# A change to a kernel

A Trainium2 kernel in raw Bass. Each change is traced through the code before it is run; then its result is given, and at the end why.

## The inputs

From the reference program:

~~~python
D_MODEL = 1024
BATCH = 1
SEQ = 128
DEPTH = 2
DEC_BATCH = 1
DEC_SEQ = 512
PAST_LEN = 128
GRID_W = 64
POS_BASE = 10000.0
N_EVEN = (DEPTH + 1) // 2
N_ODD = DEPTH // 2
N_DIR = 2
A_HEADS = 12
A_HEAD_DIM = 64
D_A = A_HEADS * A_HEAD_DIM
DECAY_LORA = 64
AAA_LORA = 64
GATE_LORA = 128
B_GROUPS = 4
B_GROUP_DIM = 64
D_B = B_GROUPS * B_GROUP_DIM
D_C = 512
CONV_WIDTH = 31
D_HEADS = 4
D_HEAD_DIM = 128
D_D = D_HEADS * D_HEAD_DIM
CHUNK = 128
N_EXPERTS = 16
D_EXPERT = 1024
EC_FACTOR = 2
RMS_EPS = 1e-6
LN_EPS = 1e-5
GN_EPS = 64e-5
kernel_name = 'hybrid_rwkv7_fnet_conformer_gmlp_ec_moe_diffusion_step'
~~~

The reference program's inputs, by name, type and shape:

~~~text
x_prompt: float32 [1, 128, 1024]
x_sample: float32 [1, 512, 1024]
state_wkv: float32 [1, 1, 2, 12, 64, 64]
c: float32 [1, 1024]
c_ctx: float32 [1024]
mod_w: float32 [2, 1024, 6144]
mod_b: float32 [2, 6144]
norm_mix: float32 [2, 1024]
norm_ffn: float32 [2, 1024]
final_norm: float32 [1024]
ev_w_in: float32 [1, 1024, 2560]
ev_w_out: float32 [1, 1024, 1024]
ev_mu_rkv: float32 [1, 3, 768]
ev_mu_wag: float32 [1, 3, 1024]
ev_w0: float32 [1, 2, 768]
ev_w1: float32 [1, 2, 1024, 64]
ev_w2: float32 [1, 2, 64, 768]
ev_a0: float32 [1, 2, 768]
ev_a1: float32 [1, 2, 1024, 64]
ev_a2: float32 [1, 2, 64, 768]
ev_g1: float32 [1, 1024, 128]
ev_g2: float32 [1, 128, 768]
ev_k_k: float32 [1, 768]
ev_k_a: float32 [1, 768]
ev_r_k: float32 [1, 12, 64]
ev_gn_w: float32 [1, 768]
ev_gn_b: float32 [1, 768]
od_w_in: float32 [1, 1024, 2048]
od_w_out: float32 [1, 1024, 1024]
od_conv_w: float32 [1, 31, 512]
od_conv_b: float32 [1, 512]
od_cln_g: float32 [1, 512]
od_cln_b: float32 [1, 512]
od_vln_g: float32 [1, 512]
od_vln_b: float32 [1, 512]
od_w_s: float32 [1, 4, 128, 128]
od_b_s: float32 [1, 4, 128]
moe_router: float32 [2, 1024, 16]
moe_router_b: float32 [2, 16]
moe_w_gate: float32 [2, 16, 1024, 1024]
moe_w_up: float32 [2, 16, 1024, 1024]
moe_w_down: float32 [2, 16, 1024, 1024]
~~~

## The kernel

This version passes the check below. Parts that the changes do not touch are left out, as marked.

~~~python
from contextlib import ExitStack, contextmanager
import numpy as np
import concourse.bass as bass
from concourse import mybir
ALU = mybir.AluOpType
ACT = mybir.ActivationFunctionType
AX = mybir.AxisListType
F32 = mybir.dt.float32
F32R = mybir.dt.float32r
U8 = mybir.dt.uint8
U32 = mybir.dt.uint32
P = 128
D = 1024
KC = D // P
NS, NP = 512, 128
T = NS + NP
NT = T // P
ST = NS // P
SEGS = ((0, 0, NS), (1, NS, T))
HP = 6
HD = 64
E = 16
CAPS, CAPP = 2 * NS // E, 2 * NP // E
CAP = CAPS + CAPP
# ... lines 25 to 44 left out
def bcast(ap, axis, n):
    ap = ap.unsqueeze(axis)
    shape = list(ap.shape)
    shape[axis] = n
    return ap.broadcast_to(shape)
def build(nc, t):
    ctx = ExitStack()
    with ctx:
        def sb(name, shape, dt=F32):
            return ctx.enter_context(nc.sbuf_tensor(name, shape, dt))
        lasting, passing = {}, {}
        scope = []
        def sem(name):
            if name.startswith(("slab", "act_done", "dve_done", "pool_done", "sp_done", "pe_done", "swdma")):
                if name not in lasting:
                    lasting[name] = ctx.enter_context(nc.semaphore(name))
                return lasting[name]
            if name not in passing:
                passing[name] = scope[-1].enter_context(nc.semaphore(name))
            return passing[name]
# ... lines 65 to 76 left out
        mod = sb("mod", [P, 2, 6, KC, 2])
        gain = sb("gain", [P, 4, KC, 2])
# ... lines 79 to 82 left out
        tokstat = sb("tokstat", [P, 2, NT])
        route_bias = sb("route_bias", [P, NT, E])
        work = {}
        ps = ctx.enter_context(nc.psum_tensor("ps", [P, 8, 512], F32))
        psf = ps[:, :, :].rearrange("p b n -> p (b n)")
        def pair(q):
            return psf[:, q * 1024:q * 1024 + T]
# ... lines 90 to 141 left out
        def route_add(pe, i, w, src, seg, start=False, stop=False):
# ... lines 143 to 184 left out
        def keep_busy(pe, bank, n):
            for _ in range(n):
                pe.matmul(ps[:, bank, 0:P], ident, ident, start=True, stop=True)
# ... lines 188 to 193 left out
        class Carve:
            def __init__(self, at=0):
                self.at = at
                self.area, self.size = work["area"], work["size"]
            def __call__(self, *shape, parts=P):
                n = int(np.prod(shape))
                ap = self.area[0:parts, self.at:self.at + n]
                self.at += n
                assert self.at <= self.size, self.at
                if len(shape) == 1:
                    return ap
                names = "abcde"[:len(shape)]
                kw = {names[i]: shape[i] for i in range(1, len(shape))}
                return ap.rearrange(f"p ({' '.join(names)}) -> p {' '.join(names)}", **kw)
        ident = C("ident")
        for name in [f"slab{n}" for n in range(8)] + ["slab_free"] + ["act_done", "dve_done", "pool_done", "sp_done", "pe_done"]:
            sem(name)
        act_done, dve_done, pool_done, sp_done = (sem(e + "_done") for e in ("act", "dve", "pool", "sp"))
        @contextmanager
        def mixer_memory(layer):
            with ExitStack() as mem:
# ... lines 215 to 218 left out
                size = 32416
                area = mem.enter_context(nc.sbuf_tensor(f"wk_{layer}", [P, size], F32))
                work.update(area=area, size=size, mix=mix, lora=lora, tables=tables, m8=m8)
# ... lines 222 to 242 stand in the diff
            act.activation(tokstat[:, 0], token_sums(q), ACT.Sqrt, bias=eps[:, 0:1]).then_inc(sem("ms_root"), 1)
# ... lines 244 to 266 left out
        def norm(l, n, prefetch=None):
# ... lines 268 to 302 left out
        def first_weights():
            cv = Carve(PAIR0[0])
            return cv(KC, 3, P), cv(2, P)
        def load_pair0(sp):
            win, w2 = first_weights()
# ... lines 308 to 318 left out
            sp.wait_ge(sem("slab_free"), 1).then_inc(sem("slab_free"), -1)
# ... lines 320 to 331 left out
            last.then_inc(sem("slab_free"), 1)
            if final:
                pe.drain().then_inc(sem("rows_ready"), 1)
        def mod_turn(pe, parts, bank=6):
# ... lines 336 to 381 left out
                    sp.sem_inc(sem("slab_free"), RING)
# ... lines 383 to 494 left out
                    def done(*names):
                        act.wait_ge(act_done, 1).then_inc(act_done, -1)
                        for name in names:
                            act.sem_inc(sem(name), 1)
# ... lines 499 to 528 left out
                    def done(n=1):
                        dve.wait_ge(dve_done, n).then_inc(dve_done, -n)
# ... lines 531 to 586 left out
        def even_heads():
# ... lines 588 to 594 left out
            win = ca(KC, 3, P)
# ... lines 596 to 604 left out
            vtok = ca(NT, P)
# ... lines 606 to 608 left out
            lw0 = ca(T)
# ... lines 610 to 614 left out
            stin = ca(2, HD)
# ... lines 616 to 625 stand in the diff
            tri = C("tri").rearrange("p (z n) -> p z n", z=2)
            lv = work["m8"]
# ... lines 628 to 642 left out
            with stage() as block:
# ... lines 644 to 663 left out
                    sp.wait_ge(sem("slab_free"), RING).then_inc(sem("slab_free"), -RING)
# ... lines 665 to 691 left out
                def _(pe):
                    HALF = ((0, HD), (HD, P))
# ... lines 694 to 952 left out
                def _(act):
                    def done(*names):
                        act.wait_ge(act_done, 1).then_inc(act_done, -1)
                        for name in names:
                            act.sem_inc(sem(name), 1)
                    def copy_raw(s, q, *names):
# ... lines 959 to 965 stand in the diff
# ... lines 966 to 1102 left out
                def _(pool):
                    pool.memset(s0, 0.0).then_inc(pool_done, 1)
                    pool.memset(gnv, 0.0).then_inc(pool_done, 1)
                    pool.wait_ge(pool_done, 2).then_inc(pool_done, -2)
# ... lines 1107 to 1113 stand in the diff
                            pool.tensor_copy(out[:, 0:NS + 1:NS], src[:, 1:NS + 2:NS]).then_inc(pool_done, 1)
                            pool.tensor_copy(out[:, NS - 1:T:NP], src[:, NS - 2:T - 1:NP]).then_inc(pool_done, 1)
# ... lines 1116 to 1126 left out
                def _(dve):
                    def done(n=1):
                        dve.wait_ge(dve_done, n).then_inc(dve_done, -n)
# ... lines 1130 to 1140 left out
                    def decay(z, lw=lw):
# ... lines 1142 to 1149 left out
                        dve.tensor_tensor(rel[:, z, :, 1:P + 1], rel[:, z, :, 1:P + 1], bcast(ctr, 2, P), ALU.subtract).then_inc(dve_done, 1)
                        dve.tensor_scalar(rel[:, z, :, 0], ctr, -1.0, None, ALU.mult).then_inc(dve_done, 1)
# ... lines 1152 to 1158 stand in the diff
                        dve.scalar_tensor_tensor(rkv[:, s], out, col("mu", s), src, ALU.mult, ALU.add).then_inc(dve_done, 1)
# ... lines 1160 to 1367 left out
        def out_proj(l):
            with stage() as block:
                @block.sync
# ... lines 1371 to 1376 stand in the diff
                        if m < 2:
                            last = out_chunk(pe, m, HP - 1, False, True)
                        else:
# ... lines 1380 to 1383 left out
                            if m == 4:
# ... lines 1385 to 1390 stand in the diff
                    sum_and_route_next(pe)
# ... lines 1392 to 1400 left out
                def _(dve):
                    fold_router(dve, l)
                    dve.wait_ge(sem("x_back"), 16).then_inc(sem("x_back"), -16)
                    for m in range(KC):
# ... lines 1405 to 1407 left out
                        for r, a, b in SEGS:
                            dve.scalar_tensor_tensor(x[:, m, a:b], pair(OUT_AT[m])[:, a:b], mod[:, l, 2, m, r:r + 1], x[:, m, a:b], ALU.mult, ALU.add).then_inc(dve_done, 1)
# ... lines 1410 to 1500 stand in the diff
                        dve.wait_ge(dve_done, n).then_inc(dve_done, -n)
# ... lines 1502 to 1512 left out
                    dve.tensor_reduce(mx, aff, AX.X, ALU.add).then_inc(dve_done, 1)
                    done()
# ... lines 1515 to 1556 stand in the diff
            XS = (xs0, xs1)
            GATE, UP, DOWN = range(3)
            MATRICES = ((GATE, 0), (UP, 0), (GATE, 1), (UP, 1), (DOWN, 0), (DOWN, 1))
            def bank_of(kind, ee):
                return 4 * ee + (0 if kind == GATE else 2)
            def across(b):
                return ps[:, b:b + 2].rearrange("p b (c s) -> p (b c) s", c=4)[:, :, 0:CAP]
            def spread(b):
                return psf[:, b * 512:b * 512 + NSP]
            def turned_hid(b):
# ... lines 1567 to 1577 stand in the diff
                            sp.wait_ge(sem("slab_free"), 1).then_inc(sem("slab_free"), -1)
                            load_raw(sp, l, i, n)
                        for n in range(RAW):
                            sp.wait_ge(sem("slab_free"), 1).then_inc(sem("slab_free"), -1)
                            load_raw(sp, l, i + 1, n)
# ... lines 1583 to 1589 stand in the diff
                @block.gpsimd
                def _(pool):
# ... lines 1592 to 1604 stand in the diff
                    pool.sem_inc(sem("ys0_free"), 1)
                    pool.sem_inc(sem("ys1_free"), 1)
                    for i in range(E // 2):
                        for ee in range(2):
# ... lines 1609 to 1614 stand in the diff
                            pool.indirect_dma_start(t["ysum"][:, :], bass.IndirectOffsetOnAxis(idx[:, e:e + 1], 0), ys[:, ee], None,
                                                    compute_op=ALU.add).then_inc(sem("swdma_y"), 16)
# ... lines 1617 to 1623 left out
                    pool.wait_ge(sem("ys1_free"), 1).then_inc(sem("ys1_free"), -1)
# ... lines 1625 to 1635 stand in the diff
                        return last
# ... lines 1637 to 1643 stand in the diff
                        return last
# ... lines 1645 to 1655 left out
                                last.then_inc(sem("slab_free"), 1)
# ... lines 1657 to 1661 left out
                        last.then_inc(sem("xs_turned"), 1)
                    def turn_hid(ee):
                        pe.wait_ge(sem("hid_ready"), 1).then_inc(sem("hid_ready"), -1)
                        for k in range(NSP // P):
                            last = pe.transpose(ps[:, 4 * ee + k // 4, (k % 4) * P:(k % 4 + 1) * P], hid[:, k * P:(k + 1) * P], ident)
# ... lines 1667 to 1673 stand in the diff
                        matrix(0, lambda: turn_xs(1))
                        pe.wait_ge(sem("y0_read"), 1).then_inc(sem("y0_read"), -1)
                        matrix(1)
                        pe.wait_ge(sem("xs_ready"), 1).then_inc(sem("xs_ready"), -1)
# ... lines 1678 to 1684 left out
                    pe.wait_ge(sem("xs_ready"), 1).then_inc(sem("xs_ready"), -1)
# ... lines 1686 to 1699 left out
                    keep_busy(pe, 0, 6)
                    sum_x(pe, 1)
# ... lines 1702 to 1711 stand in the diff
                        for q in range(2):
                            act.activation(ys[0:CAPS, ee, 512 * q:512 * q + 512], ps[64 * q:64 * q + CAPS, bank_of(DOWN, ee)], ACT.Copy).then_inc(act_done, 1)
# ... lines 1714 to 1721 left out
                    def copy_hid(ee):
                        act.wait_ge(sem("samples_turned"), 1).then_inc(sem("samples_turned"), -1)
                        act.activation(hid_slots(XS[ee])[0], turned_hid(4 * ee)[0], ACT.Copy).then_inc(sem("hT_ready"), 1)
# ... lines 1725 to 1738 stand in the diff
# ... lines 1739 to 1743 left out
# ... lines 1744 to 1752 stand in the diff
                            dve.wait_ge(dve_done, 1).then_inc(dve_done, -1)
                            for k, (a, b) in enumerate(((0, 512), (512, NSP))):
                                dve.scalar_tensor_tensor(hid[:, a:b], th[:, a:b], half[:, ee, k:k + 1], spread(bank_of(UP, ee))[:, a:b], ALU.mult, ALU.mult).then_inc(dve_done, 1)
                            dve.wait_ge(dve_done, 2).then_inc(dve_done, -2)
# ... lines 1757 to 1772 stand in the diff
                    for m in range(KC):
# ... lines 1774 to 1777 left out
# ... lines 1778 to 1802 stand in the diff
            sq = cv(2, T)
            root = cv(T)
# ... lines 1805 to 1808 left out
            B, A, V_, U = 4, 0, 12, 8
            turned = lambda q: (q + 1) % 3
            place = lambda q: pair(turned(q) if q < 3 else q)
# ... lines 1812 to 1815 left out
# ... lines 1816 to 1828 stand in the diff
# ... lines 1829 to 1835 left out
                    def tile(m, by, ready):
# ... lines 1837 to 1843 stand in the diff
                        for (a, b), s in zip(both, src):
# ... lines 1845 to 1866 left out
                    for c in range(KC):
                        pe.wait_ge(sem("h_sample"), 1).then_inc(sem("h_sample"), -1)
# ... lines 1869 to 1875 stand in the diff
                    tile(A, "dve", "tile_a")
# ... lines 1877 to 1921 left out
                    where = (2, 0, 1)
# ... lines 1923 to 2038 left out
                def _(dve):
# ... lines 2040 to 2059 left out
                    def taps(c, first, last):
                        for k in range(first, last):
                            src = xp[:, c, k:k + WO]
                            to = acc[:, c] if k % 2 == 0 else acc2
# ... lines 2064 to 2088 left out
                    def scale(dst, tag, c):
# ... lines 2090 to 2127 left out
                    for c in range(4):
# ... lines 2129 to 2134 stand in the diff
                            dve.scalar_tensor_tensor(x[:, m, a:b], place(out_place(m))[:, a:b], mod[:, 1, 2, m, r:r + 1], x[:, m, a:b], ALU.mult, ALU.add).then_inc(dve_done, 1)
# ... lines 2136 to 2157 stand in the diff
    p = np.arange(P)
# ... lines 2159 to 2195 left out
def kernel(**inputs):
# ... lines 2197 to 2229 left out
    t["hrow"] = nc.dram_tensor("hrow", (T, D), F32).ap()
    t["xsave"] = nc.dram_tensor("xsave", (D, T), F32).ap()
    t["ysum"] = nc.dram_tensor("ysum", (T, D), F32).ap()
# ... lines 2233 to 2237 left out
~~~

## The check

Each version is built for the chip and then run in the instruction-level simulator with its race detector on. The run must end, and the outputs must be finite and agree with the reference within bounds. A version can fail by a data race, a semaphore race, a deadlock, NaN or inf, wrong values, a read of memory that it has not written, or a refusal by the build. The simulator fills memory that was never written with NaN and refuses most reads of bytes that still belong to an earlier tile.

## Change 1, to the kernel above

~~~diff
--- before.py
+++ after.py
@@ -222,21 +222,26 @@
                 yield
                 work.clear()
         RAW = 6
+        raw = nc.alloc_sbuf_tensor_at("raw", [P, RAW, 4, D], F32, offset=nc.sbuf_usable_end // 32 * 32 - RAW * 4 * D * 4)
+        LOW, HIGH = 7968, 7968 + 4 * 4 * D
+        def slot(l, n):
+            return (n + 2 * l) % RAW
         @contextmanager
         def expert_memory(layer):
             with ExitStack() as mem:
                 def tile(name, shape, dt=F32):
                     work[name] = mem.enter_context(nc.sbuf_tensor(f"{name}_{layer}", shape, dt))
-                tile("raw", [P, RAW, 4, D])
                 tile("xs0", [P, KC, CAPS + 32])
                 tile("xs1", [P, KC, CAPS + 32])
                 tile("rows", [P, NT, D])
                 tile("diag", [P, 2, KC, P])
-                tile("shift", [P, 2, D])
+                tile("low", [P, 2048])
                 tile("idx", [CAP, E + 2], U32)
-                tile("pick", [48, CAPS], U32)
+                tile("pick", [80, CAPS], U32)
+                tile("idx_a", [CAPS, E], U32)
+                tile("first_wins", [CAPS, E], U8)
                 tile("val", [CAP, E + 2])
-                work.update(area=work["raw"][:, RAW - 1:].rearrange("p a c n -> p (a c n)"), size=4 * D)
+                work.update(area=work["low"], size=2048)
                 yield
                 work.clear()
         def root_rates(act, q=3):
@@ -616,10 +621,10 @@
             sout = ca(2, HD)
             stmp = ca(2, P)
             ecc = ca(2, NT)
-            raw, shf, rkv, kk = x[:, 0:2], x[:, 2:4], x[:, 4:7], x[:, 7]
+            proj, shf, rkv, kk = x[:, 0:2], x[:, 2:4], x[:, 4:7], x[:, 7]
             lw = (lw0, kk)
-            icl = (raw[:, 0], shf[:, 0])
-            ysb, yc, ysq, root, gate = raw[:, 0], raw[:, 1], lw0, rkv[:, 1], shf[:, 1]
+            icl = (proj[:, 0], shf[:, 0])
+            ysb, yc, ysq, root, gate = proj[:, 0], proj[:, 1], lw0, rkv[:, 1], shf[:, 1]
             place = (1, 0, 1)
             headones = C("headones")
             eye64 = C("eye64")
@@ -959,7 +964,7 @@
                         act.wait_ge(sem("e_ready"), 1).then_inc(sem("e_ready"), -1)
                         if s == VV:
                             act.wait_ge(sem("r_shifted"), 1).then_inc(sem("r_shifted"), -1)
-                        act.activation(raw[:, place[s]], pair(q), ACT.Copy).then_inc(act_done, 1)
+                        act.activation(proj[:, place[s]], pair(q), ACT.Copy).then_inc(act_done, 1)
                         done("raw_ready", "e_read", *names)
                     def decay_tanh(z, lw=lw, q=None):
                         if z == 0:
@@ -1107,7 +1112,7 @@
                     pool.sem_inc(sem("s0_zero"), 1)
                     with pool.Fori(0, HP) as i:
                         for s in (K, Q, VV):
-                            src, out = raw[:, place[s]], shf[:, place[s]]
+                            src, out = proj[:, place[s]], shf[:, place[s]]
                             pool.wait_ge(sem("raw_ready"), 1).then_inc(sem("raw_ready"), -1)
                             pool.tensor_tensor(out[:, 1:T - 1], src[:, 0:T - 2], src[:, 2:T], ALU.add).then_inc(pool_done, 1)
                             pool.wait_ge(pool_done, 1).then_inc(pool_done, -1)
@@ -1152,7 +1157,7 @@
                         done(2)
                         dve.sem_inc(sem("rel_ready"), 1)
                     def shift(s):
-                        src, out = raw[:, place[s]], shf[:, place[s]]
+                        src, out = proj[:, place[s]], shf[:, place[s]]
                         dve.wait_ge(sem("shf_ready"), 1).then_inc(sem("shf_ready"), -1)
                         dve.scalar_tensor_tensor(out, out, 0.5, src, ALU.mult, ALU.subtract).then_inc(dve_done, 1)
                         done()
@@ -1371,6 +1376,10 @@
                 def _(sp):
                     load_router(sp, l)
                     sp.dma_start(x[:, :, :], t["xsave"].rearrange("(c p) n -> p c n", p=P)).then_inc(sem("x_back"), 16)
+                    load_raw(sp, l, 0, 0)
+                    sp.wait_ge(sem("first_out_used"), 1).then_inc(sem("first_out_used"), -1)
+                    for n in range(1, RAW):
+                        load_raw(sp, l, 0, n)
                 @block.tensor
                 def _(pe):
                     for m in range(KC):
@@ -1385,6 +1394,8 @@
                                 sum_router(pe)
                             for c in range(KC):
                                 last = out_chunk(pe, m, c, c == 0, c == KC - 1)
+                                if m == 2 and c == 0:
+                                    last.then_inc(sem("first_out_used"), 1)
                         last.then_inc(sem("out_ready"), 1)
                         if m == KC - 2:
                             sum_and_route_first(pe)
@@ -1410,91 +1421,96 @@
                         dve.wait_ge(dve_done, 2).then_inc(dve_done, -2)
                         dve.sem_inc(sem("out_read"), 1)
                         dve.sem_inc(sem("x_ready"), 1)
-        def norm_route(l, prefetch):
+        def norm_route(l):
             idx, val, pick, hrow = work["idx"], work["val"], work["pick"], work["rows"]
-            diag, shift = work["diag"], work["shift"]
+            diag, idx_a, first_wins = work["diag"], work["idx_a"][:, :], work["first_wins"][:, :]
             cv = Carve()
+            zero = cv(D)
             aff = cv(NT, E)
             lg = cv(NT, E)
             mx = cv(NT)
             warm = cv(1)
-            left = cv(NS, parts=48)
-            vi = cv(2, CAPS, parts=48)
+            HALF_N = NS // 2
+            left = cv(2, HALF_N, parts=80)
+            vi = cv(2, CAPS, parts=80)
+            turned_vi = cv(2, CAPS, parts=80)
             m8v = vi[:, 1]
-            zero = cv(D)
+            A, B, PR = slice(0, E), slice(32, 32 + E), slice(64, 64 + E)
             with stage() as block:
                 @block.sync
                 def _(sp):
-                    prefetch(sp)
-                    sp.wait_ge(sem("zero_ready"), 1).then_inc(sem("zero_ready"), -1)
+                    if l == 1:
+                        load_raw(sp, l, 0, RAW - 2)
                     for tt in range(NT):
-                        sp.dma_start(t["ysum"][tt * P:(tt + 1) * P, :], zero).then_inc(sem("rows_out"), 16)
-                    for tt in range(NT):
-                        sp.wait_ge(sem("hrow_ready"), 1).then_inc(sem("hrow_ready"), -1)
+                        sp.wait_ge(sem("hrow_ready"), 2).then_inc(sem("hrow_ready"), -2)
                         sp.dma_start(t["hrow"][tt * P:(tt + 1) * P, :], hrow[:, tt]).then_inc(sem("rows_out"), 16)
-                    sp.wait_ge(sem("rows_out"), 32 * NT).then_inc(sem("rows_out"), -32 * NT)
                 @block.gpsimd
                 def _(pool):
-                    pool.memset(zero, 0.0).then_inc(pool_done, 1)
+                    for r in range(2):
+                        pool.tensor_tensor(diag[:, r], bcast(ident, 1, KC), bcast(gain[:, 2 * l + 1, :, r], 2, P), ALU.mult).then_inc(sem("diag_ready"), 1)
+                        if r == 0:
+                            pool.memset(left[:, 0], -1.0).then_inc(sem("left_ready"), 1)
                     pool.memset(idx[:, E:], 0).then_inc(pool_done, 1)
                     pool.memset(val[:, E:], 0.0).then_inc(pool_done, 1)
-                    pool.memset(left, -1.0).then_inc(pool_done, 1)
-                    pool.memset(vi, 0.0).then_inc(pool_done, 1)
-                    pool.wait_ge(pool_done, 5).then_inc(pool_done, -5)
-                    pool.sem_inc(sem("zero_ready"), 1)
-                    pool.sem_inc(sem("left_ready"), 1)
-                    for r in range(2):
-                        pool.tensor_tensor(diag[:, r], bcast(ident, 1, KC), bcast(gain[:, 2 * l + 1, :, r], 2, P), ALU.mult).then_inc(sem("diag_ready"), 1)
-                    pool.wait_ge(sem("shift_kept"), 4).then_inc(sem("shift_kept"), -4)
-                    for tt in range(NT):
-                        pool.wait_ge(sem("hrow_scaled"), 2).then_inc(sem("hrow_scaled"), -2)
-                        pool.tensor_tensor(hrow[:, tt], hrow[:, tt], shift[:, tt // ST], ALU.add).then_inc(sem("hrow_ready"), 1)
+                    pool.memset(zero, 0.0).then_inc(pool_done, 1)
+                    pool.wait_ge(pool_done, 3).then_inc(pool_done, -3)
+                    pool.wait_ge(sem("rows_out"), 16 * NT).then_inc(sem("rows_out"), -16 * NT)
+                    pool.wait_ge(sem("idx_ready"), 1).then_inc(sem("idx_ready"), -1)
+                    for ee in range(2):
+                        fetch_rows(pool, ee, ee)
                 @block.tensor
                 def _(pe):
-                    def turn_shift(n):
-                        for k in range(4):
-                            last = pe.matmul(ps[:, n, k * P:(k + 1) * P], bcast(mod[:, l, 3, 4 * (n % 2) + k, n // 2], 1, P), ident, start=True, stop=True)
-                        last.then_inc(sem("turned"), 1)
                     def turn_x(n):
                         tt = n // 2
-                        pe.wait_ge(sem("turned_read"), 1).then_inc(sem("turned_read"), -1)
+                        if n == 0 or n == 2 * ST:
+                            pe.wait_ge(sem("diag_ready"), 1).then_inc(sem("diag_ready"), -1)
+                        if n >= 4:
+                            pe.wait_ge(sem("turned_read"), 1).then_inc(sem("turned_read"), -1)
                         for k in range(4):
                             c = 4 * (n % 2) + k
                             last = pe.matmul(ps[:, n % 4, k * P:(k + 1) * P], x[:, c, tt * P:(tt + 1) * P], diag[:, tt // ST, c], start=True, stop=True)
                         last.then_inc(sem("turned"), 1)
-                    for n in range(4):
-                        turn_shift(n)
+                    keep_busy(pe, 4, 7)
+                    turn_x(0)
+                    turn_x(1)
                     pe.wait_ge(sem("aff_ready"), 1).then_inc(sem("aff_ready"), -1)
-                    for tt in range(ST):
-                        pe.transpose(ps[0:E, 5, tt * P:(tt + 1) * P], aff[:, tt], ident)
-                    pe.matmul(ps[32:32 + E, 6, 0:P], aff[:, ST], ident, start=True, stop=True, tile_position=(0, 32)).then_inc(sem("affT_ready"), 1)
-                    pe.wait_ge(sem("diag_ready"), 2).then_inc(sem("diag_ready"), -2)
-                    for n in range(10):
+                    for tt in range(2):
+                        last = pe.matmul(ps[B, 6, tt * P:(tt + 1) * P], aff[:, 2 + tt], ident, start=True, stop=True, tile_position=(0, 32))
+                    last.then_inc(sem("second_turned"), 1)
+                    pe.matmul(ps[PR, 4, 0:P], aff[:, ST], ident, start=True, stop=True, tile_position=(0, 64))
+                    for tt in range(2):
+                        last = pe.transpose(ps[A, 5, tt * P:(tt + 1) * P], aff[:, tt], ident)
+                    last.then_inc(sem("first_turned"), 1)
+                    for n in range(2, 2 * NT):
                         turn_x(n)
                     pe.wait_ge(sem("turned_read"), 4).then_inc(sem("turned_read"), -4)
+                    keep_busy(pe, 0, 14)
                     pe.wait_ge(sem("picked"), 1).then_inc(sem("picked"), -1)
                     for k in range(2):
-                        pe.transpose(ps[0:CAPS, 4, k * E:(k + 1) * E], vi[0:E, k], ident[0:E, 0:E])
-                        last = pe.matmul(ps[CAPS:CAP, 4, k * E:(k + 1) * E], vi[32:32 + E, k, 0:CAPP], ident[32:32 + E, 32:32 + E], start=True, stop=True, tile_position=(32, 64))
+                        pe.matmul(ps[0:CAPS, 4, k * E:(k + 1) * E], vi[A, k], ident[A, A], start=True, stop=True)
+                        pe.matmul(ps[0:CAPS, 4, (2 + k) * E:(3 + k) * E], turned_vi[B, k], ident[B, B], start=True, stop=True, tile_position=(32, 0))
+                        last = pe.matmul(ps[CAPS:CAP, 4, k * E:(k + 1) * E], vi[PR, k, 0:CAPP], ident[PR, PR], start=True, stop=True, tile_position=(64, 64))
                     last.then_inc(sem("chosen_ready"), 1)
+                    keep_busy(pe, 0, 6)
                 @block.scalar
                 def _(act):
                     act.activation(tokstat[:, 0], route_sums()[:, :, E], ACT.Sqrt, bias=eps[:, 0:1]).then_inc(sem("ms_root"), 1)
                     act.activation(warm, eps[:, 0:1], ACT.Exp)
                     act.wait_ge(sem("lg_ready"), 1).then_inc(sem("lg_ready"), -1)
                     act.activation(aff, lg, ACT.Exp).then_inc(sem("exp_done"), 1)
-                    for n in range(4):
-                        act.wait_ge(sem("turned"), 1).then_inc(sem("turned"), -1)
-                        act.activation(shift[:, n // 2, 512 * (n % 2):512 * (n % 2) + 512], ps[:, n], ACT.Copy).then_inc(act_done, 1)
+                    def kept():
                         act.wait_ge(act_done, 1).then_inc(act_done, -1)
                         act.sem_inc(sem("turned_read"), 1)
-                        act.sem_inc(sem("shift_kept"), 1)
-                    for n in range(10):
+                        act.sem_inc(sem("hrow_ready"), 1)
+                    act.wait_ge(sem("second_turned"), 1).then_inc(sem("second_turned"), -1)
+                    act.wait_ge(sem("left_ready"), 1).then_inc(sem("left_ready"), -1)
+                    act.activation(left[B, 0], ps[B, 6, 0:HALF_N], ACT.Copy).then_inc(sem("second_left"), 1)
+                    for n in range(2 * NT):
                         act.wait_ge(sem("turned"), 1).then_inc(sem("turned"), -1)
-                        act.activation(hrow[:, n // 2, 512 * (n % 2):512 * (n % 2) + 512], ps[:, n % 4], ACT.Identity, scale=tokstat[:, 1, n // 2:n // 2 + 1]).then_inc(act_done, 1)
-                        act.wait_ge(act_done, 1).then_inc(act_done, -1)
-                        act.sem_inc(sem("turned_read"), 1)
-                        act.sem_inc(sem("hrow_scaled"), 1)
+                        act.activation(hrow[:, n // 2, 512 * (n % 2):512 * (n % 2) + 512], ps[:, n % 4], ACT.Copy, scale=tokstat[:, 1, n // 2:n // 2 + 1]).then_inc(act_done, 1)
+                        if n:
+                            kept()
+                    kept()
                 @block.vector
                 def _(dve):
                     def done(n=1):
@@ -1515,42 +1531,67 @@
                     dve.reciprocal(mx, mx).then_inc(dve_done, 1)
                     done()
                     dve.tensor_tensor(aff, aff, bcast(mx, 2, E), ALU.mult).then_inc(sem("aff_ready"), 1)
-                    dve.wait_ge(sem("left_ready"), 1).then_inc(sem("left_ready"), -1)
-                    dve.wait_ge(sem("affT_ready"), 1).then_inc(sem("affT_ready"), -1)
-                    dve.tensor_copy(left[0:E], ps[0:E, 5]).then_inc(dve_done, 1)
-                    dve.tensor_copy(left[32:32 + E, 0:NP], ps[32:32 + E, 6, 0:P]).then_inc(dve_done, 1)
+                    dve.wait_ge(sem("first_turned"), 1).then_inc(sem("first_turned"), -1)
+                    dve.wait_ge(sem("second_left"), 1).then_inc(sem("second_left"), -1)
+                    dve.tensor_copy(left[A, 0], ps[A, 5, 0:HALF_N]).then_inc(dve_done, 1)
+                    dve.tensor_copy(left[PR, 0, 0:NP], ps[PR, 4, 0:NP]).then_inc(dve_done, 1)
                     done(2)
+                    def at(n):
+                        return (80 if n < CAPP // 8 else 32 + E), slice(8 * n, 8 * n + 8)
+                    def where(n):
+                        top, k = at(n)
+                        dve.max_index(pick[0:top, k], m8v[0:top, k], left[0:top, n % 2]).then_inc(dve_done, 1)
                     for n in range(CAPS // 8):
-                        top = 48 if n < CAPP // 8 else E
-                        at = slice(8 * n, 8 * n + 8)
-                        dve.max(m8v[0:top, at], left[0:top]).then_inc(dve_done, 1)
-                        done()
-                        dve.max_index(pick[0:top, at], m8v[0:top, at], left[0:top]).then_inc(dve_done, 1)
+                        top, k = at(n)
+                        dve.max(m8v[0:top, k], left[0:top, n % 2]).then_inc(sem("found"), 1)
+                        if n:
+                            where(n - 1)
+                        dve.wait_ge(sem("found"), 1).then_inc(sem("found"), -1)
                         if n < CAPS // 8 - 1:
-                            dve.match_replace(left[0:top], m8v[0:top, at], left[0:top], -1.0).then_inc(dve_done, 1)
-                            done()
-                        done()
-                    dve.tensor_copy(vi[0:E, 0], pick[0:E]).then_inc(dve_done, 1)
-                    dve.tensor_scalar(vi[32:32 + E, 0, 0:CAPP], pick[32:32 + E, 0:CAPP], float(NS), None, ALU.add).then_inc(dve_done, 1)
+                            dve.match_replace(left[0:top, (n + 1) % 2], m8v[0:top, k], left[0:top, n % 2], -1.0).then_inc(sem("without"), 1)
+                            dve.wait_ge(sem("without"), 1).then_inc(sem("without"), -1)
+                    where(CAPS // 8 - 1)
+                    done(CAPS // 8)
+                    dve.tensor_copy(vi[A, 0], pick[A]).then_inc(dve_done, 1)
+                    dve.tensor_scalar(turned_vi[B, 0], pick[B, ::-1], float(HALF_N), None, ALU.add).then_inc(dve_done, 1)
+                    dve.tensor_copy(turned_vi[B, 1], m8v[B, ::-1]).then_inc(dve_done, 1)
+                    dve.tensor_scalar(vi[PR, 0, 0:CAPP], pick[PR, 0:CAPP], float(NS), None, ALU.add).then_inc(dve_done, 1)
+                    done(4)
+                    dve.sem_inc(sem("picked"), 1)
+                    got = ps[0:CAP, 4, 0:4 * E].rearrange("p (h k e) -> p h k e", h=2, k=2)
+                    dve.wait_ge(sem("chosen_ready"), 1).then_inc(sem("chosen_ready"), -1)
+                    dve.tensor_copy(val[0:CAPS, 0:E], got[0:CAPS, 0, 1]).then_inc(dve_done, 1)
+                    dve.tensor_copy(idx[0:CAPS, 0:E], got[0:CAPS, 1, 0]).then_inc(dve_done, 1)
+                    dve.tensor_copy(idx_a, got[0:CAPS, 0, 0]).then_inc(dve_done, 1)
+                    dve.tensor_copy(idx[CAPS:CAP, 0:E], got[CAPS:CAP, 0, 0]).then_inc(dve_done, 1)
+                    dve.tensor_scalar(val[CAPS:CAP, 0:E], got[CAPS:CAP, 0, 1], 0.5, None, ALU.mult).then_inc(dve_done, 1)
+                    done(5)
+                    dve.tensor_tensor(first_wins, val[0:CAPS, 0:E], got[0:CAPS, 1, 1], ALU.is_ge).then_inc(dve_done, 1)
+                    done()
+                    dve.copy_predicated(idx[0:CAPS, 0:E], first_wins, idx_a).then_inc(dve_done, 1)
+                    dve.tensor_tensor(val[0:CAPS, 0:E], val[0:CAPS, 0:E], got[0:CAPS, 1, 1], ALU.max).then_inc(dve_done, 1)
                     done(2)
-                    dve.sem_inc(sem("picked"), 1)
-                    dve.wait_ge(sem("chosen_ready"), 1).then_inc(sem("chosen_ready"), -1)
-                    dve.tensor_copy(idx[:, 0:E], ps[0:CAP, 4, 0:E]).then_inc(dve_done, 1)
-                    dve.tensor_scalar(val[:, 0:E], ps[0:CAP, 4, E:2 * E], 0.5, None, ALU.mult).then_inc(dve_done, 1)
-                    done(2)
+                    dve.sem_inc(sem("idx_ready"), 1)
+                    dve.tensor_scalar(val[0:CAPS, 0:E], val[0:CAPS, 0:E], 0.5, None, ALU.mult).then_inc(dve_done, 1)
+                    done()
         def load_raw(sp, l, i, n):
             name, ee = (("moe_w_gate", 0), ("moe_w_up", 0), ("moe_w_gate", 1), ("moe_w_up", 1), ("moe_w_down", 0), ("moe_w_down", 1))[n // 2]
             w = t[name][l].rearrange("(q e) (k c p) n -> q e k p c n", e=2, k=2, p=P)
             src = w[i, ee, n % 2] if isinstance(i, int) else w[bass.ds(i, 1), ee, n % 2].rearrange("a p c n -> p (a c) n")
-            sp.dma_start(work["raw"][:, n % RAW], src).then_inc(sem(f"slab{n % RAW}"), 16)
+            sp.dma_start(raw[:, slot(l, n)], src).then_inc(sem(f"slab_raw{slot(l, n)}"), 16)
+        def fetched_rows():
+            return h[:, :, :].rearrange("p c n -> p (c n)")[0:CAP, 2 * D:4 * D].rearrange("p (e n) -> p e n", e=2)
+        def fetch_rows(pool, ee, e):
+            idx = work["idx"]
+            pool.indirect_dma_start(fetched_rows()[:, ee], None, t["hrow"][:, :], bass.IndirectOffsetOnAxis(idx[:, e:e + 1], 0)).then_inc(sem(f"swdma_x{ee}"), 16)
         def experts(l):
-            raw, xs0, xs1, rows, idx, val = (work[k] for k in ("raw", "xs0", "xs1", "rows", "idx", "val"))
+            xs0, xs1, rows, idx, val = (work[k] for k in ("xs0", "xs1", "rows", "idx", "val"))
             NSP = 512 + 256
             ys = rows[0:CAP, 0:2]
             hf = h[:, :, :].rearrange("p c n -> p (c n)")
             hid = hf[:, 0:NSP]
             th = hf[:, D:D + NSP]
-            xtok = hf[0:CAP, 2 * D:4 * D].rearrange("p (e n) -> p e n", e=2)
+            xtok = fetched_rows()
             half = hf[:, 4 * D:4 * D + 4].rearrange("p (e s) -> p e s", s=2)
             vals = hf[:, 4 * D + 4:4 * D + 4 + 2 * (E + 2)].rearrange("p (e s) -> p e s", s=2)
             total = rows
@@ -1567,11 +1608,15 @@
                 return ps[:, b].rearrange("p (j h t) -> p j h t", j=4, h=2), ps[:, b + 1, 0:256].rearrange("p (k g t) -> p k g t", k=2, g=4)
             def hid_slots(xs):
                 return xs[:, :, 0:CAPS].rearrange("p (h j) t -> p j h t", h=2), xs[:, :, CAPS:].rearrange("p (g k) t -> p k g t", g=4)
+            zero = Carve()(D)
             with stage() as block:
                 @block.sync
                 def _(sp):
                     sp.wait_ge(sem("first_rows"), 1).then_inc(sem("first_rows"), -1)
-                    load_raw(sp, l, 0, RAW - 1)
+                    if l == 1:
+                        load_raw(sp, l, 0, RAW - 1)
+                    for tt in range(NT):
+                        sp.dma_start(t["ysum"][tt * P:(tt + 1) * P, :], zero).then_inc(sem("swdma_zero"), 16)
                     sp.wait_ge(sem("slab_free"), 1).then_inc(sem("slab_free"), -1)
                     with sp.Fori(0, E // 2 - 1) as i:
                         for n in range(RAW, 12):
@@ -1583,7 +1628,11 @@
                     for n in range(RAW, 12):
                         sp.wait_ge(sem("slab_free"), 1).then_inc(sem("slab_free"), -1)
                         load_raw(sp, l, E // 2 - 1, n)
-                    sp.wait_ge(sem("slab_free"), RAW - 1).then_inc(sem("slab_free"), 1 - RAW)
+                    if l == 0:
+                        load_odd(sp)
+                        sp.wait_ge(sem("slab_free"), RAW - 5).then_inc(sem("slab_free"), 5 - RAW)
+                    else:
+                        sp.wait_ge(sem("slab_free"), RAW - 1).then_inc(sem("slab_free"), 1 - RAW)
                     sp.wait_ge(sem("all_added"), 1).then_inc(sem("all_added"), -1)
                     for q in range(4):
                         sp.dma_start(total[:, :, q * 256:(q + 1) * 256], t["ysum"].rearrange("(t p) n -> p t n", p=P)[:, :, q * 256:(q + 1) * 256]).then_inc(sem(f"total{q}"), 16)
@@ -1592,13 +1641,11 @@
                     fetched = [l * (E // 2 + 1) * 16] * 2
                     added = l * E * 16
                     def fetch(ee, e):
-                        pool.indirect_dma_start(xtok[:, ee], None, t["hrow"][:, :], bass.IndirectOffsetOnAxis(idx[:, e:e + 1], 0)).then_inc(sem(f"swdma_x{ee}"), 16)
+                        fetch_rows(pool, ee, e)
                     def here(ee):
                         fetched[ee] += 16
                         pool.wait_ge(sem(f"swdma_x{ee}"), fetched[ee])
                         pool.sem_inc(sem(f"xtok{ee}"), 1)
-                    fetch(0, 0)
-                    fetch(1, 1)
                     here(0)
                     here(1)
                     pool.sem_inc(sem("first_rows"), 1)
@@ -1609,6 +1656,8 @@
                             pool.wait_ge(sem(f"xtok{ee}_free"), 1).then_inc(sem(f"xtok{ee}_free"), -1)
                             fetch(ee, 2 * i + 2 + ee)
                             here(ee)
+                        if i == 0:
+                            pool.wait_ge(sem("swdma_zero"), 16 * NT).then_inc(sem("swdma_zero"), -16 * NT)
                         for ee in range(2):
                             pool.wait_ge(sem(f"ys{ee}_ready"), 1).then_inc(sem(f"ys{ee}_ready"), -1)
                             e = 2 * i + ee
@@ -1625,11 +1674,12 @@
                 @block.tensor
                 def _(pe):
                     def slab_in(m, k):
-                        pe.wait_ge(sem(f"slab{(2 * m + k) % RAW}"), 16).then_inc(sem(f"slab{(2 * m + k) % RAW}"), -16)
+                        name = f"slab_raw{slot(l, 2 * m + k)}"
+                        pe.wait_ge(sem(name), 16).then_inc(sem(name), -16)
                     def samples(m, c):
                         kind, ee = MATRICES[m]
                         for to in (0, 64):
-                            last = pe.matmul(ps[to:to + CAPS, bank_of(kind, ee)], XS[ee][:, c, 0:CAPS], raw[:, (2 * m + c // 4) % RAW, c % 4, 8 * to:8 * to + 512],
+                            last = pe.matmul(ps[to:to + CAPS, bank_of(kind, ee)], XS[ee][:, c, 0:CAPS], raw[:, slot(l, 2 * m + c // 4), c % 4, 8 * to:8 * to + 512],
                                              start=c == 0, stop=c == KC - 1, tile_position=(0, to))
                             if c == 0 and to == 0 and m % 2 == 0:
                                 last.then_inc(sem("slab_free"), 1)
@@ -1637,7 +1687,7 @@
                     def prompts(m, c):
                         kind, ee = MATRICES[m]
                         for to in range(0, P, 32):
-                            last = pe.matmul(ps[to:to + 32, bank_of(kind, ee) + 1, 0:256], XS[ee][:, c, CAPS:], raw[:, (2 * m + c // 4) % RAW, c % 4, 8 * to:8 * to + 256],
+                            last = pe.matmul(ps[to:to + 32, bank_of(kind, ee) + 1, 0:256], XS[ee][:, c, CAPS:], raw[:, slot(l, 2 * m + c // 4), c % 4, 8 * to:8 * to + 256],
                                              start=c == 0, stop=c == KC - 1, tile_position=(0, to))
                             if c == 0 and to == 0 and m % 2 == 1:
                                 last.then_inc(sem("slab_free"), 1)
@@ -1667,7 +1717,7 @@
                             if k == 3:
                                 last.then_inc(sem("samples_turned"), 1)
                         last.then_inc(sem("prompts_turned"), 1)
-                    keep_busy(pe, 7, 18)
+                    keep_busy(pe, 7, 12)
                     turn_xs(0)
                     with pe.Fori(0, E // 2) as i:
                         pe.wait_ge(sem("xs_ready"), 1).then_inc(sem("xs_ready"), -1)
@@ -1702,10 +1752,6 @@
                     turn_sums(pe)
                 @block.scalar
                 def _(act):
-                    def copy_xs(ee):
-                        act.wait_ge(sem("xs_turned"), 1).then_inc(sem("xs_turned"), -1)
-                        act.sem_inc(sem(f"xtok{ee}_free"), 1)
-                        act.activation(XS[ee][:, :, 0:CAP], across(4 * ee), ACT.Copy).then_inc(sem("xs_ready"), 1)
                     def take_y(ee):
                         act.wait_ge(sem("acc_ready"), 1).then_inc(sem("acc_ready"), -1)
                         act.wait_ge(sem(f"ys{ee}_free"), 1).then_inc(sem(f"ys{ee}_free"), -1)
@@ -1725,14 +1771,10 @@
                     def two_experts(first):
                         if not first:
                             take_y(1)
-                        copy_xs(1)
                         for ee in range(2):
                             tanh_gate(ee)
                             copy_hid(ee)
                         take_y(0)
-                        copy_xs(0)
-                    act.wait_ge(sem("pads_zero"), 1).then_inc(sem("pads_zero"), -1)
-                    copy_xs(0)
                     act.sem_inc(sem("y0_read"), 1)
                     act.sem_inc(sem("y1_read"), 1)
                     two_experts(True)
@@ -1744,9 +1786,17 @@
                     copy_sums(act)
                 @block.vector
                 def _(dve):
+                    def shift_xs(ee):
+                        dve.wait_ge(sem("xs_turned"), 1).then_inc(sem("xs_turned"), -1)
+                        dve.sem_inc(sem(f"xtok{ee}_free"), 1)
+                        for r, a, b in ((0, 0, CAPS), (1, CAPS, CAP)):
+                            dve.tensor_tensor(XS[ee][:, :, a:b], across(4 * ee)[:, :, a:b], bcast(mod[:, l, 3, :, r], 2, b - a), ALU.add).then_inc(dve_done, 1)
+                        dve.wait_ge(dve_done, 2).then_inc(dve_done, -2)
+                        dve.sem_inc(sem("xs_ready"), 1)
                     def two_experts(which):
                         dve.tensor_copy(half, vals[:, which]).then_inc(dve_done, 1)
                         dve.wait_ge(dve_done, 1).then_inc(dve_done, -1)
+                        shift_xs(1)
                         for ee in range(2):
                             dve.wait_ge(sem("tanh_ready"), 1).then_inc(sem("tanh_ready"), -1)
                             dve.scalar_tensor_tensor(th, th, 1.0, spread(bank_of(GATE, ee)), ALU.add, ALU.mult).then_inc(dve_done, 1)
@@ -1757,16 +1807,17 @@
                             dve.sem_inc(sem("hid_ready"), 1)
                             dve.wait_ge(sem("prompts_turned"), 1).then_inc(sem("prompts_turned"), -1)
                             dve.tensor_copy(hid_slots(XS[ee])[1], turned_hid(4 * ee)[1]).then_inc(sem("hT_ready"), 1)
+                        shift_xs(0)
                     dve.memset(vals, 0.0).then_inc(dve_done, 1)
                     for xs in XS:
                         dve.memset(xs[:, :, CAPS:], 0.0).then_inc(dve_done, 1)
                     dve.wait_ge(dve_done, 3).then_inc(dve_done, -3)
-                    dve.sem_inc(sem("pads_zero"), 1)
                     for q in range(2):
                         dve.tensor_copy(vals[64 * q:64 * q + CAPS, :, 0], val[0:CAPS]).then_inc(dve_done, 1)
                     for q in range(4):
                         dve.tensor_copy(vals[32 * q:32 * q + CAPP, :, 1], val[CAPS:CAP]).then_inc(dve_done, 1)
                     dve.wait_ge(dve_done, 6).then_inc(dve_done, -6)
+                    shift_xs(0)
                     two_experts(slice(0, 2))
                     with dve.Fori(0, E // 2 - 1) as i:
                         two_experts(bass.ds(2 * i + 2, 2))
@@ -1778,25 +1829,28 @@
                         dve.sem_inc(sem("sum_read"), 1)
                         dve.sem_inc(sem("x_ready"), 1)
         def load_odd(sp):
-            for q in (1, 0, 3, 2):
-                sp.dma_start(odd_weights()[:, q], t["od_w_in"][:, q * 512:(q + 1) * 512].rearrange("(c p) n -> p c n", p=P)).then_inc(sem(f"slab{4 + q}"), 16)
-        def odd_weights():
-            return Carve(4 * T)(4, KC, 512)
+            for q in ODD_AT:
+                sp.wait_ge(sem("slab_free"), 1).then_inc(sem("slab_free"), -1)
+                sp.dma_start(odd_weights(q), t["od_w_in"][:, q * 512:(q + 1) * 512].rearrange("(c p) n -> p c n", p=P)).then_inc(sem(f"slab{4 + q}"), 16)
+        ODD_AT = (1, 0, 3, 2)
+        def odd_weights(q):
+            return raw[:, ODD_AT.index(q)].rearrange("p k n -> p (k n)").rearrange("p (c n) -> p c n", c=KC)
         def odd_mixer():
             PADW = 15
             W = T + 4 * PADW
             WO = W - 2 * PADW
             OFF = NS + 2 * PADW
             mix = work["mix"]
-            win = odd_weights()
-            wout = win[:, 0:2].rearrange("p q c n -> p (q c n)").rearrange("p (q c n) -> p q c n", q=4, c=KC)
+            win = [odd_weights(q) for q in range(4)]
+            wout = raw[:, 0:2].rearrange("p s k n -> p (s k n)").rearrange("p (q c n) -> p q c n", q=4, c=KC)
             cv = Carve()
             vn = cv(4, T)
-            cv = Carve(4 * T + 4 * KC * 512)
             xp = cv(4, W)
+            vtok = cv(NT, 512)
+            assert cv.at <= LOW
+            cv = Carve(HIGH)
             acc = cv(4, WO)
             acc2 = cv(WO)
-            vtok = cv(NT, 512)
             ws = cv(4, P)
             bs = cv(4, P, parts=1)
             th = cv(2, T)
@@ -1816,13 +1870,15 @@
             with stage() as block:
                 @block.sync
                 def _(sp):
-                    load_odd(sp)
                     sp.dma_start(ws, t["ws"].rearrange("p (h n) -> p h n", h=4)).then_inc(sem("ws_in"), 16)
                     sp.dma_start(bs, t["bs"].rearrange("a (h n) -> a h n", h=4)).then_inc(sem("ws_in"), 16)
                     load_router(sp, 1)
                     sp.wait_ge(sem("ab_done"), 1).then_inc(sem("ab_done"), -1)
                     for q in range(4):
                         sp.dma_start(wout[:, q], t["od_w_out"][:, q * 256:(q + 1) * 256].rearrange("(c p) n -> p c n", p=P)).then_inc(sem("wout_in"), 16)
+                    sp.wait_ge(sem("mixers_done"), 1).then_inc(sem("mixers_done"), -1)
+                    for n in range(4):
+                        load_raw(sp, 1, 0, n)
                 @block.tensor
                 def _(pe):
                     reader = []
@@ -1837,7 +1893,7 @@
                         q = take(by)
                         for a, b in both:
                             for c in range(KC):
-                                last = pe.matmul(place(q)[:, a:b], win[:, m // 4, c, m % 4 * P:(m % 4 + 1) * P], h[:, c, a:b], start=c == 0, stop=c == KC - 1)
+                                last = pe.matmul(place(q)[:, a:b], win[m // 4][:, c, m % 4 * P:(m % 4 + 1) * P], h[:, c, a:b], start=c == 0, stop=c == KC - 1)
                         last.then_inc(sem(ready), 1)
                     def mean(c, src, tag):
                         pe.wait_ge(sem(tag + "_in"), 1).then_inc(sem(tag + "_in"), -1)
@@ -1869,7 +1925,7 @@
                         pe.wait_ge(sem("h_prompt"), 1).then_inc(sem("h_prompt"), -1)
                         for m, q in zip((B, B + 1), first):
                             for a, b in both:
-                                last = pe.matmul(place(q)[:, a:b], win[:, m // 4, c, m % 4 * P:(m % 4 + 1) * P], h[:, c, a:b], start=c == 0, stop=c == KC - 1)
+                                last = pe.matmul(place(q)[:, a:b], win[m // 4][:, c, m % 4 * P:(m % 4 + 1) * P], h[:, c, a:b], start=c == 0, stop=c == KC - 1)
                             if c == KC - 1:
                                 last.then_inc(sem("tile_b"), 1)
                     pe.wait_ge(sem("slab4"), 16).then_inc(sem("slab4"), -16)
@@ -2129,6 +2185,7 @@
                         scale(cd, "c", c)
                     for c in range(4):
                         mix_c(c)
+                    dve.sem_inc(sem("mixers_done"), 1)
                     for m in range(KC):
                         dve.wait_ge(sem("out_ready"), 1).then_inc(sem("out_ready"), -1)
                         for r, a, b in SEGS:
@@ -2136,22 +2193,17 @@
                         dve.wait_ge(dve_done, 2).then_inc(dve_done, -2)
                         dve.sem_inc(sem("dve_read"), 1)
                         dve.sem_inc(sem("x_ready"), 1)
-        def fill(l):
-            def go(sp):
-                for n in range(RAW - 1):
-                    load_raw(sp, l, 0, n)
-            return go
         with mixer_memory(0):
             opening()
             even_heads()
             out_proj(0)
         with expert_memory(0):
-            norm_route(0, fill(0))
+            norm_route(0)
             experts(0)
         with mixer_memory(1):
             odd_mixer()
         with expert_memory(1):
-            norm_route(1, fill(1))
+            norm_route(1)
             experts(1)
             norm(None, None)
 def _constants():
~~~

### Trace

**Step 1, hunks in order.**
- `raw` becomes a fixed tensor of 6 × 4096 words at the SBUF end, with `slot(l, n)`, LOW = 7968 and HIGH = 24352. The expert tiles lose `raw` and `shift` and gain `low`, `idx_a` and `first_wins`; `pick` grows to 80 rows.
- The even mixer renames its local `raw` to `proj` (four hunks).
- `out_proj` prefetches slabs 0 to 5, those after slab 0 gated by `first_out_used`.
- `norm_route` splits the sample search into two halves on partitions 0 and 32, with prompts on 64. It writes banks 0-6, drops the row shift, and fetches rows on the gpsimd queue.
- `load_raw` uses `slab_raw{slot}`.
- `experts` zeroes `ysum` under `swdma_zero`, calls `load_odd` at its end, and moves the xs copy from ACT to DVE as `shift_xs`.
- `odd_mixer` takes `win` and `wout` from `raw`, carves around it, and prefetches after `mixers_done`. `fill` goes.

**Step 2, space.** The `low` carve is 1024+80+80+5+1+512+128+128 = 1958 words, within 2048. The odd low carve is 2560+2800+2560 = 7920, within 7968. The printed items from HIGH reach 24352+2680+670+512+512+1280+1280+640 = 31926 of 32416. The remaining carves, and the tiles that fix where the mixer area starts against `raw`, are left out, so the overlay cannot be checked here.

**Step 3, slab slots.** For l = 0, slots are n % 6. For l = 1, n = 0..3 go to slots 2, 3, 4, 5 after `mixers_done`, n = 4 to slot 0 in `norm_route`, and n = 5 to slot 1 in `experts`. `wout` sits in slots 0 and 1, which are refilled only in later stages. Slots 2 and 3 held q = 3 and 2 of `win`, and slots 4 and 5 cover the HIGH carve; the last mixing work stands before `mixers_done` on DVE. Whether PE or ACT still reads HIGH bytes afterwards lies in lines left out.

In `out_proj`, the slab 0 load starts at once and the others after the first m = 2 chunk. The operands' places are not printed.

**Step 4, `slab_free`.** Waits per layer were 1 + 7·12 + 6 + 5 = 96. For l = 0 the last five become four in `load_odd` plus `RAW - 5` = 1, again 96. The first increment precedes any freed slab and is absorbed by the lone wait, so the four waits in `load_odd` release slabs 6..9 of the last trip, which are slots 0..3. Those are exactly the slots `ODD_AT.index(q)` writes. The new semaphore names `slab_raw{slot}` and `swdma_zero` begin with "slab" or "swdma", so `sem` keeps them lasting.

**Step 5, PE and ACT in `norm_route`.** `turn_x(0)` and `turn_x(8)` each take one `diag_ready`, from two pool increments in order. Trips 4..9 take six `turned_read` and the tail takes four, ten in all. `if n: kept()` gives nine and the last gives one, so ten agree. Does the delayed `act_done` wait confuse two activations? Both increments come from one FIFO engine, so wait number k is met by activation k-1. `hrow_ready` gets 10 and sp takes 5·2. Five stores give `rows_out` 80, which the pool waits for in full before gathering from `hrow`.

`keep_busy(pe, 4, 7)` writes bank 4 at the start, while ACT and DVE read `route_sums()`. The bank of those sums is left out.

**Step 6, the search loop.** At n = 0, `max` reads `left[:, 0]` and `match_replace` writes `left[:, 1]` over 80 rows. At n = 1, `where(0)` reads `left[:, 0]`, then `match_replace` writes `left[:, 0]`. Can that overwrite reach `where(0)`? It is a same-engine write after read, and VectorE is strict FIFO. The Trainium skill's VectorE page has a next operation start after the pipe drains and warns about reads after writes; those have `found` and `without` between them. At n = 2, top falls to 48, covering A and B only. At n = 7 there is no replacement, and `where(7)` follows. `dve_done` gets 7 + 1 = 8 = `CAPS // 8`.

Rows outside A, B and PR hold -1 from the memset, ordered through `left_ready` and `second_left`. Dropping the `vi` memset is harmless: PE reads `vi[A]`, `turned_vi[B]` and `vi[PR, k, 0:CAPP]`, all written before `picked`.

**Step 7, the merge.** Taking the larger of a[i] and b[63-i], from two descending lists, yields the top 64 of the union. B's indices gain 256. `got[.., 1, k]` is column (2+k)·16, as PE writes it. `first_wins` is formed before `val` changes, with `done()` between; each DVE instruction has at most one PSUM input. `copy_predicated` uses a U8 mask and U32 data. `idx_ready` follows `done(2)`, so the pool reads final indices.

**Step 8, row tiles in bank 4.** `ps[0:CAPS, 4, k * E:...]` is written from row group 0, then `ps[0:CAPS, 4, (2 + k) * E:...]` with `tile_position=(32, 0)`, with nothing between. Both write quadrants 0 and 1 of bank 4. The Trainium skill's PSUM page says different row tiles may not write one bank and quadrant at the same time, and reports an error at four or more columns; these are 16. That is a chip hazard. On the other side, the TensorE page says matmuls start and end in program order, and the columns are disjoint. Whether the race detector counts two writes of one engine as a conflict is not printed. This suspicion stays open.

**Step 9, fetch and zero.** Rows 0 and 1 are fetched in the earlier stage on `swdma_x0` and `swdma_x1`; `here` still waits for base + 16, with nine fetches per layer. `zero` is the first carve in both functions, filled before the pool's `pool_done` wait. `swdma_zero` reaches 80 and the pool takes 80 before the first add into `ysum`.

**Step 10, `shift_xs`.** `xs_turned`: PE gives 1 + 8 + 8 = 17, DVE takes 1 + 16. `xs_ready`: 17 given, and PE takes 16 in the loop plus one after. ACT no longer takes `xs_turned` or gives `xs_ready`, and `pads_zero` disappears on both sides. ACT's `take_y(1)` reads banks 6 and 7 while DVE reads banks 4 and 5. The shift is added after the gather, per partition and segment, which replaces the old row add since columns 0..63 are samples and 64..79 prompts. The pad columns stay zero at the start.

**Step 11, forecast.** The printed counts balance and the values agree. The open risks are the row tiles of step 8, the hidden bank of `route_sums`, and the overlay of the mixer area on `raw`. The riskiest new access is the early slab load into mixer bytes, closed as far as printed by `sp.wait_ge(sem("mixers_done"), 1)` and `first_out_used`. A pass is the likelier outcome, with a race as the main alternative.

Verdict before the run: it passes the check (chance of passing: 66 in 100).

### Result

The version failed with a data race.

~~~text
RaceCondition: Single-core race (core 0)
WRITE(low_0) without proper synchronization with prior op READ(low_0) which is DVE instruction #994, but this WRITE is only synchronized with DVE instructions through #993.
Prior Instruction I-10804 : DVE MaxIndex out=[dt.uint32@pick_0_set:[[64, 80], [1, 8]]] in=[dt.float32@low_0_set+1766:[[2048, 80], [1, 8]], dt.float32@low_0_set+1190:[[2048, 80], [1, 256]]]  update:S[dve_done]++1
Current Instruction I-10806 : DVE MatchReplace out=[dt.float32@low_0_set+1190:[[2048, 80], [1, 256]]] in=[dt.float32@low_0_set+1774:[[2048, 80], [1, 8]], dt.float32@low_0_set+1446:[[2048, 80], [1, 256]]] imm_value=-1.0  update:S[without]++1
~~~

## Trying a fix

The prior op, DVE #994, is the MaxIndex of `where(0)` at n = 1: it reads `left[:, 0]` at word 1190 (1024 + 80 + 80 + 5 + 1). The current MatchReplace reads `left[:, 1]` at 1446 and writes `left[:, 0]` at 1190. Its wait on `found` covers only the preceding Max, #993; `where(0)` signals `dve_done`, first waited for in `done(CAPS // 8)` after the loop. Change 1 moved the search behind `max` and so lost the old `done()` before the overwrite. Step 6 saw this write after read but let FIFO order excuse it. Every trip from n = 1 to 6 has the same slip. A repair must wait for `where(n - 1)` before `match_replace`. A third buffer would only postpone the reuse; the wait keeps both halves and the new issue order.

~~~diff
--- before.py
+++ after.py
@@ -1547,4 +1547,5 @@
                         if n:
                             where(n - 1)
+                            done()
                         dve.wait_ge(sem("found"), 1).then_inc(sem("found"), -1)
                         if n < CAPS // 8 - 1:
@@ -1552,5 +1553,5 @@
                             dve.wait_ge(sem("without"), 1).then_inc(sem("without"), -1)
                     where(CAPS // 8 - 1)
-                    done(CAPS // 8)
+                    done()
                     dve.tensor_copy(vi[A, 0], pick[A]).then_inc(dve_done, 1)
                     dve.tensor_scalar(turned_vi[B, 0], pick[B, ::-1], float(HALF_N), None, ALU.add).then_inc(dve_done, 1)
~~~

Each `match_replace` from n = 1 on now follows a completed `where(n - 1)`. The eight `dve_done` increments are taken by seven waits in the loop, the one at n = 7 included, and one after the last `where`, so the count returns to zero before the copies. No space changes. The remaining risk is a fault hidden behind this one: the row tiles in bank 4, the bank of `route_sums`, the delayed `act_done` waits, or the overlay of `raw` on mixer memory. Chance of passing: 73 in 100.

The patched version failed with a data race.

~~~text
PsumBankConflict: PSUM bank conflict (core 0): PE WRITE(ps) and the earlier PE WRITE(ps) both use PSUM bank 4, partitions 0-31, and nothing orders them: the earlier instruction is PE instruction #6056 and engine PE is only synchronized with PE instructions through #6041. PSUM collision: two Tensor Engine matmuls from different row tiles (stationary operands at SBUF partitions 0 and 32, tiling mode 32x64) write the same PSUM bank quadrant (partitions 0-63 and 0-63) without ordering. The PE array runs different row tiles of one tiling mode concurrently; on trn2 this is NRT error 1004 (PSUM_COLLISION) at 4 or more fp32 columns per matmul and silently wrong sums at 1-2 columns. Order the two with a semaphore wait, or put them on different banks. (neuron-cc's scheduler fences such pairs, in a pass concourse does not run; Tile serializes the accesses to each PSUM bank.)
[cut]
~~~

### A second try, on top of the first

The data race on `low_0` is no longer reported; a fault in `norm_route` that it hid now shows. Step 8 suspected it, with `tile_position=(32, 0)` in bank 4. The message, whose end is cut, names the current PE write and the earlier PE #6056; #6041 is how far PE is synchronized. After `picked`, PE writes A from stationary operands at partition 0, then B from partition 32, both to partitions 0-63 of bank 4. No wait parts them, and disjoint columns do not help. Change 1 added the B line. The A matmul of k = 1 follows the B matmul of k = 0 in the same way, so one wait is not enough. The B results need another bank. Bank 5 serves: DVE has finished its `left[A, 0]` copy before `picked`.

~~~diff
--- before.py
+++ after.py
@@ -1489,5 +1489,5 @@
                     for k in range(2):
                         pe.matmul(ps[0:CAPS, 4, k * E:(k + 1) * E], vi[A, k], ident[A, A], start=True, stop=True)
-                        pe.matmul(ps[0:CAPS, 4, (2 + k) * E:(3 + k) * E], turned_vi[B, k], ident[B, B], start=True, stop=True, tile_position=(32, 0))
+                        pe.matmul(ps[0:CAPS, 5, k * E:(k + 1) * E], turned_vi[B, k], ident[B, B], start=True, stop=True, tile_position=(32, 0))
                         last = pe.matmul(ps[CAPS:CAP, 4, k * E:(k + 1) * E], vi[PR, k, 0:CAPP], ident[PR, PR], start=True, stop=True, tile_position=(64, 64))
                     last.then_inc(sem("chosen_ready"), 1)
@@ -1560,5 +1560,5 @@
                     done(4)
                     dve.sem_inc(sem("picked"), 1)
-                    got = ps[0:CAP, 4, 0:4 * E].rearrange("p (h k e) -> p h k e", h=2, k=2)
+                    got = ps[0:CAP, 4:6, 0:2 * E].rearrange("p h (k e) -> p h k e", k=2)
                     dve.wait_ge(sem("chosen_ready"), 1).then_inc(sem("chosen_ready"), -1)
                     dve.tensor_copy(val[0:CAPS, 0:E], got[0:CAPS, 0, 1]).then_inc(dve_done, 1)
~~~

Row tile 0 writes partitions 0-63 of bank 4, row tile 32 the same partitions of bank 5, and row tile 64 only partitions 64-79 of bank 4, a different quadrant. With `h` as the bank, every `got` index keeps its meaning, and `chosen_ready` still follows the last matmul in queue order. Counts and space stay as they are. The remaining risk is a third fault in the later prefetch, the mixer overlay or the experts stage, which the run may not have reached. Chance of passing: 77 in 100.

The patched version passed the check.

The runs confirm both faults, and the patch cures both, though it was not run on a chip. Some statements of the tries are false or say too much. "lost the old `done()` before the overwrite": within a trip the old loop had no wait between `max_index` and the `match_replace` that overwrote what it read. "A third buffer would only postpone the reuse": each trip's `found` wait would then cover `where(n - 2)`, the last reader. So a wait for `where(n - 1)` is one repair and not the only one, though a third half of 256 words would need a larger `low`. In the second try, "The B results need another bank" is too strong: the message also allows a semaphore wait between the two row tiles, wherever one follows the other.

## Why change 1 failed

For the `left` pair the detector asks for a semaphore wait that covers the earlier DVE read; queue order did not satisfy it. That is not shown to hold for every such pair: before the change, `max_index` and an in-place `match_replace` stood on one `left` with no wait between them, and that version passed. The old waits for `max_index` stood at the end of the trip, after that overwrite; the change removed them, but none had stood between the read and its overwrite. What it added is the deferred `where(n - 1)`, issued behind the `max` that `found` covers. Whether this pair does harm on a chip is not shown: no run here was on one, and the stale reads that the VectorE page measures are reads after writes.

For bank 4 the rule is in the Trainium skill's PSUM page: different row tiles of one tiling mode need ordering, or separate banks, wherever they write the same bank and quadrant. Before the change the two row tiles shared bank 4 but not a quadrant: one wrote `ps[0:CAPS]`, the other `ps[CAPS:CAP]`, which starts at partition 64.

The trace in hindsight. Step 6 went wrong. It asked the right question, "Can that overwrite reach `where(0)`?", and closed it with strict FIFO and the pipe drain. FIFO is issue order, and the VectorE page adds that a next operation that is not held starts earlier. Every operand of the loop starts at partition 0, so the page's start-quadrant test gives no hold. What the step said of `found` and `without` is true of the reads after writes, but neither covers this read.

Step 8 named the second fault and rightly left it open; the second run reported it. In-order matmuls and disjoint columns, which the step set against it, do not answer the PSUM page or the check. The patched version separates the row tiles by bank. Step 11 left the pair of step 6 out of its open risks and called the early slab load the riskiest new access; the patched version passed with that load as it was. The counts in steps 2, 4 and 6 recount correctly.

To carry over. When a Vector loop moves a reader past the instruction whose semaphore is waited for, find which instruction increments each waited semaphore, and check that a wait covers the delayed read before its buffer is rewritten.
